# A change to a kernel

A Trainium2 kernel in raw Bass. Each change is traced through the code before it is run; then its result is given, and at the end why.

## The inputs

From the reference program:

~~~python
D_MODEL = 1024
BATCH = 1
SEQ = 512
DEPTH = 1
HEAD_DIM = 64
ROPE_THETA = 10000.0
RMS_EPS = 1e-6
NEG_INF = -1e30
Q_BLOCK = 64
A_HEADS = 8
IDX_HEADS = 8
IDX_DIM = 32
DSA_TOPK_MAX = 256
B_HEADS = 8
B_KV_HEADS = 2
B_GROUP = B_HEADS // B_KV_HEADS
CMP_LEN = 32
CMP_STRIDE = 16
CMP_HIDDEN = 128
SLC_LEN = 64
SLC_TOPN = 16
WINDOW = 512
N_GROUPS = 4
EXPERTS_PER_GROUP = 8
N_EXPERTS = N_GROUPS * EXPERTS_PER_GROUP
TOP_K_INNER = 2
D_EXPERT = 256
MOE_BLOCK = 256
IN_SPLITS = (A_HEADS * HEAD_DIM, HEAD_DIM, HEAD_DIM, IDX_HEADS * IDX_DIM, IDX_DIM, IDX_HEADS,
             B_HEADS * HEAD_DIM, 6 * B_KV_HEADS * HEAD_DIM, 3 * B_HEADS, D_MODEL, D_MODEL)
IN_WIDTH = sum(IN_SPLITS)
SPLIT_POINTS = tuple(int(v) for v in np.cumsum(IN_SPLITS)[:-1])
N_HEADS = 8
QK_NOPE_DIM = 128
QK_ROPE_DIM = 64
V_HEAD_DIM = 128
Q_LORA_RANK = 3 * D_MODEL // 8
KV_LORA_RANK = D_MODEL // 4
Q_BLOCK_2 = 128
CONV_CHANNELS = D_MODEL
CONV_WIDTH = 31
D_FF = 4 * D_MODEL
N_BRANCHES = 2
def setup_inputs(seed=0):
    out = dict(first_inputs(seed))
    for name, value in second_inputs(seed + 1).items():
        if name != "x":
            out[name + "_2"] = value
    for name, value in third_inputs(seed + 2).items():
        if name != "x":
            out[name + "_3"] = value
    return out
def setup_inputs(seed=0):
    import zlib
    import numpy as np
    out = dict(_drawn_inputs(seed))
    spreads = {}
    factors = {'b_group': 8.0, 'fox_bf_3': 4.84}
    for name, (base, spread) in spreads.items():
        noise = np.random.default_rng([zlib.crc32(name.encode()), seed]).standard_normal(out[name].shape)
        drawn = base * np.exp(spread * noise) if base else spread * noise
        out[name] = jnp.asarray(drawn.astype(out[name].dtype))
    for name, factor in factors.items():
        out[name] = (out[name] * factor).astype(out[name].dtype)
    return out
~~~

## The kernel

This version passes the check below. Parts that the changes do not touch are left out, as marked.

~~~python
from collections import deque
from contextlib import ExitStack
import numpy as np
import concourse.bass as bass
from concourse import mybir
ALU = mybir.AluOpType
ACT = mybir.ActivationFunctionType
F32 = mybir.dt.float32
F32R = mybir.dt.float32r
U32 = mybir.dt.uint32
I32 = mybir.dt.int32
AX = mybir.AxisListType.X
P = 128
L = 512
D = 1024
NT = 4
# ... lines 17 to 89 left out
        self.go, self.own, self.ends, self.name = engine, own, ends, name
# ... lines 91 to 95 left out
    def inc(self, signal, key=None, by=1):
        signal.n += by
        if key is not None:
            assert signal.at.get(key, signal.n) == signal.n, key
            signal.at[key] = signal.n
        self.last = (signal.sem, signal.n)
        return signal.sem, by
# ... lines 103 to 106 left out
class Slab:
    def __init__(self, slot, pieces, before):
        self.slot, self.pieces, self.before, self.freed, self.also = slot, pieces, before, None, []
class Norm:
    def __init__(self, tag, K, n, acc, ring, root, bank):
        self.tag, self.K, self.n, self.acc, self.ring, self.root, self.bank = tag, K, n, acc, ring, root, bank
    def square(self, k):
        return self.acc if k == 0 else self.ring[(k - 1) % len(self.ring)]
def build(nc, a, out):
    with ExitStack() as ctx:
        V, A, T = nc.vector, nc.scalar, nc.tensor
        def sb(name, shape, dt=F32):
            return ctx.enter_context(nc.sbuf_tensor(name, shape, dt))
        def signal(name):
            s = Signal(ctx.enter_context(nc.semaphore(name)))
            signals.append(s)
            return s
        signals = []
        KB = 1024
        RBASE = (nc.sbuf_base + 31) // 32 * 32
        sb("region", [P, 42 * KB + 8])
        def at(name, off, shape, dt=F32):
            return nc.alloc_sbuf_tensor_at(name, shape, dt, offset=RBASE + off)
        NSLOT = 4
        slots = [at(f"w{i}", 16 * KB * i, [P, 4096]) for i in range(NSLOT)]
        slots += [at(f"w{4 + i}", o, [P, 2048]) for i, o in enumerate((0, 8 * KB, 80 * KB, 80 * KB + 38400))]
        slots += [at(f"w{8 + i}", o, [P, n]) for i, (o, n) in enumerate(
            ((0, 2304), (9216, 2304), (18 * KB, 1024), (22 * KB, 1024), (26 * KB, 1024)))]
        slots += [at("w13", 64 * KB, [P, 4096])]
        slots += [at(f"w{14 + i}", (116 + 8 * i) * KB, [P, 2048]) for i in range(5)]
        pair = [(at(f"ws{i}h", o * KB, [P, 1024], F32R), at(f"ws{i}l", (o + 4) * KB, [P, 1024], F32R))
                for i, o in enumerate((48, 56, 160))]
        ps = [ctx.enter_context(nc.psum_tensor(f"ps{i}", [P, 512], F32)) for i in range(8)]
# ... lines 140 to 153 left out
        class Room:
            def __init__(self, base, size):
                self.base, self.size, self.top = base, size, 0
            def __call__(self, *shape):
                n = int(np.prod(shape))
# ... lines 159 to 161 left out
                return v.rearrange("p (a b) -> p a b", b=shape[1]) if len(shape) == 2 else v
        mm, tp = signal("s_mm"), signal("s_tp")
        ev, hi, own_a = signal("s_ev"), signal("s_hi"), signal("s_act")
        dv, lo, own_v = signal("s_dv"), signal("s_lo"), signal("s_dve")
        pl = signal("s_pl")
        own_p, own_s, own_t = signal("s_pool"), signal("s_sp"), signal("s_pe")
        land = [signal(f"s_land{i}") for i in range(len(slots))]
        in_con, in_rest, in_x, in_pos = signal("s_con"), signal("s_rest"), [signal(f"s_x{j}") for j in range(4)], signal("s_pos")
        in_sw, in_z = signal("s_sw"), [signal("s_z0"), signal("s_z1")]
        in_l, out_row = signal("s_l"), [signal(f"s_row{i}") for i in range(NT)]
# ... lines 172 to 187 left out
        slabs, in_slot = [], {}
        def slab(slot, pieces):
            slabs.append(Slab(slot, pieces, in_slot.get(slot)))
            in_slot[slot] = len(slabs) - 1
            return len(slabs) - 1
        def columns(slot, w, cols, K=8):
            n = sum(m for _, m in cols)
            pieces, off = [], 0
            for c0, m in cols:
                pieces.append((slots[slot][:, 0:K * n].rearrange("p (k n) -> p k n", k=K)[:, :, off:off + m],
                               w[:, c0:c0 + m].rearrange("(k p) n -> p k n", p=P)))
                off += m
            s = slab(slot, pieces)
            return s, slots[slot][:, 0:K * n].rearrange("p (k n) -> p k n", k=K)
        def landed(s):
            return land[slabs[s].slot](s)
        tiles, in_pair, next_pair, low_on_pool = [], {}, [0], set()
        def tile(s, v, K, ring=(0, 1, 2)):
            b = ring[next_pair[0] % len(ring)]
            next_pair[0] += 1
            tiles.append((s, v, K, b, in_pair.get(b)))
            in_pair[b] = len(tiles) - 1
        def stream(slot, w, cols, K=8, ring=(0, 1, 2)):
            s, v = columns(slot, w, cols, K)
            first = len(tiles)
            for c in range(0, sum(m for _, m in cols), P):
                tile(s, v[:, :, c:min(c + P, v.shape[2])], K, ring)
# ... lines 215 to 229 stand in the diff
                t = e.tile
                if t in low_on_pool:
# ... lines 232 to 238 stand in the diff
            return e.go
        def pe_tile(e, t, bank, src, arrived=None):
            e.wait_ge(*lo(("lo", t)))
            p, K = pair_of(t), tiles[t][2]
            for k in range(K):
                high, low = (s[k] if isinstance(s, list) else s[:, k, :] for s in src[0:2])
# ... lines 245 to 248 left out
                i = e.go.matmul(bank, p[1][:, k, :], high, start=False, stop=k == K - 1)
            i.then_inc(*e.inc(mm, ("tile", t)))
        def products(e, bank, pairs, key):
            n = len(pairs)
            for j, (lt, rt) in enumerate(pairs):
                i = e.go.matmul(bank, lt, rt, start=j == 0, stop=j == n - 1)
            i.then_inc(*e.inc(mm, key))
# ... lines 256 to 259 left out
        def products_at(e, items, key):
            for dst, lt, rt in items:
# ... lines 262 to 265 left out
        def turns(e, items, key):
            for dst, src in items:
                k = src.shape[0]
# ... lines 269 to 279 left out
        def pe_sum(e, N):
            e.wait_ge(*dv((N.tag, "add", N.K - 1)))
            products_at(e, [(N.bank[:, i:i + 1], N.acc[:, P * i:P * i + P], ones[:, 0:1]) for i in range(NT)], (N.tag, "sum"))
        def pe_sum_most(e, N):
            e.wait_ge(*dv((N.tag, "add", N.K - 2)))
            for i in range(NT):
                e.go.matmul(N.bank[:, i:i + 1], N.acc[:, P * i:P * i + P], ones[:, 0:1], start=i == 0, stop=False, skip_group_check=True)
        def pe_sum_last(e, N):
            e.wait_ge(*ev((N.tag, "sq", N.K - 1)))
            s = N.square(N.K - 1)
            for i in range(NT):
                m = e.go.matmul(N.bank[:, i:i + 1], s[:, P * i:P * i + P], ones[:, 0:1], start=False, stop=True, skip_group_check=True)
            m.then_inc(*e.inc(mm, (N.tag, "sum")))
        def act_root(e, N):
            e.wait_ge(*mm((N.tag, "sum")))
            e.wait_ge(*dv("eps"))
            e.go.activation(N.root, N.bank[:, 0:NT], ACT.Sqrt, bias=eps, scale=1.0 / N.n).then_inc(*e.inc(ev, (N.tag, "root")))
# ... lines 297 to 299 left out
        def pe_spread(e, N):
            e.wait_ge(*dv((N.tag, "recip")))
            items = []
            for i in range(NT):
                c = N.root[:, i:i + 1]
                items.append((N.bank[:, P * i:P * i + P], bass.AP(tensor=c.tensor, offset=c.offset, ap=[c.ap[0], [0, P]]), ident))
            products_at(e, items, (N.tag, "row"))
        def pe_gram(e, N, k, src):
            for i in range(NT):
                s = src[:, P * i:P * i + P]
                m = e.go.matmul(N.bank[:, P * i:P * i + P], s, s, start=k == 0 and i == 0, stop=k == N.K - 1 and i == NT - 1)
            m.then_inc(*e.inc(mm, (N.tag, "gram", k)))
        def dve_diagonal(e, N):
            def four(v):
                return v.rearrange("p (i n) -> p i n", i=NT)
            e.wait_ge(*mm((N.tag, "gram", N.K - 1)))
            every = bass.AP(tensor=ident.tensor, offset=ident.offset, ap=[ident.ap[0], [0, NT], *ident.ap[1:]])
# ... lines 317 to 319 left out
        def act_root_of(e, N):
            e.wait_ge(*dv((N.tag, "sum")))
            e.go.activation(N.root, N.root, ACT.Sqrt, bias=eps, scale=1.0 / N.n).then_inc(*e.inc(ev, (N.tag, "root")))
        def dve_row(e, N):
            e.wait_ge(*mm((N.tag, "row")))
        TWO = 2 * np.pi
# ... lines 326 to 328 left out
        def dve_angles(e, tag, w, pos, ang, kk):
# ... lines 330 to 332 left out
            for j, shift in ((0, 0.25), (1, 0.0)):
# ... lines 334 to 344 left out
                if shift:
                    e.go.tensor_scalar(dst, dst, float(np.pi / 2), None, ALU.add).then_inc(*e.inc(own_v))
# ... lines 347 to 354 left out
        def angle_rest(e, tag, w, j, shift, ang, kk):
# ... lines 356 to 362 left out
            if shift:
                e.go.tensor_scalar(dst, dst, float(np.pi / 2), None, ALU.add).then_inc(*e.inc(own_v))
# ... lines 365 to 373 left out
        w1 = a["w_in"]
        room = Room(arena, ARENA)
        qa, ka, va = room(4, 512), room(512), room(4, 64)
        qi, ki = room(2, 512), room(512)
        gi = room(4, 32)
        qbn, qbr = room(4, 512), room(4, 512)
        kcr, vcr = room(512), room(512)
        ksl, kwi = room(512), room(512)
        vsl, vwi = room(4, 128), room(4, 128)
# ... lines 383 to 387 left out
        mx8 = room(8)
        hid = room(2, 64)
        small_w = room(256)
        pe_b = room(2, 32)
        HP_A = 96
        hpE = pair_at("hpa", 16)
# ... lines 394 to 438 stand in the diff
        def raw_of(g):
            m = g - G_Q
            return qbn[:, m, :] if first[g][5] == "both" else tm[nth[g] % 4][:]
        def p1_sp(e):
            for j in range(4):
                e.go.dma_start(x[:, 2 * j:2 * j + 2, :], a["xT"][256 * j:256 * j + 256, :].rearrange("(k p) n -> p k n", p=P)
# ... lines 445 to 447 left out
            load_slabs(e, sA[1] + 1)
            e.go.dma_start(con[:, 256:NCONST], a["consts"][:, 256:NCONST]).then_inc(*e.inc(in_rest, "con", 16))
            src = a["positions"]
            e.go.dma_start(posi1, bass.AP(tensor=src.tensor, offset=src.offset, ap=[[0, P], [1, 512]])
                           ).then_inc(*e.inc(in_pos, 1, 16))
        def p1_act(e):
            e.tile_end = split_t[NG - 5]
# ... lines 455 to 463 left out
            for g in range(NG):
                kind, dst, b = first[g][5], first[g][6], ps[g % 4]
                if kind in ("rope", "rope32"):
                    e.wait_ge(*dv(("roped", nth[g] - 4)))
                if kind in ("rope", "rope32", "both"):
                    dst = raw_of(g)
                e.wait_ge(*p1_done(g)[0](p1_done(g)[1]))
# ... lines 471 to 479 stand in the diff
                    e.go.activation(dst, b[:], ACT.Copy, scale=f).then_inc(*e.inc(own_a))
                    e.wait_ge(*dv(("sw", r - 3) if r >= 3 else ("h1", 7)))
                    for q in range(4):
                        to, of = 32 * q, 32 * (q ^ 1)
                        e.go.activation(ps[5 + r % 3][to:to + 32, :], b[of:of + 32, :], ACT.Copy, scale=f if q % 2 else -f
                                        ).then_inc(*e.inc(ev if q == 3 else own_a, ("p1", g) if q == 3 else None))
                else:
                    e.go.activation(dst, b[:, 0:n], ACT.Copy).then_inc(*e.inc(ev, ("p1", g)))
                act_hi(e, p1_ahead(g))
                if g == NG - 2:
                    e.tile_end = gate_t[0]
                    act_hi(e, gate_t[0])
                if g == 1:
                    act_sines(e, "a1", 0)
                if g == G_VC:
                    for which, (raw, gr) in enumerate(((kcr, G_KC), (vcr, G_VC))):
                        e.wait_ge(*ev(("p1", gr)))
                        for q in range(2):
                            e.go.dma_start(z2[which][0:64, q, :], raw[64 * q:64 * q + 64, :]).then_inc(*e.inc(in_z[which], None, 16))
# ... lines 499 to 508 stand in the diff
            e.go.memset(eps, 1e-6).then_inc(*e.inc(dv, "eps"))
            for o, n in ((ZPE[0] - 480, 512), (ZPE[1], 32)):
                e.go.memset(arena[:, o:o + n], 0.0).then_inc(*e.inc(own_v))
            e.wait_ge(*in_x[0]("x"))
            for k in range(1, 8):
                dve_fold(e, n1, k)
            dve_recip(e, n1)
            dve_row(e, n1)
            e.wait_ge(*in_con("con"))
            for k in range(8):
                e.go.scalar_tensor_tensor(out=h[:, k, :], in0=x[:, k, :], scalar=vcol("norm_mix", k), in1=n1.bank[:],
                                          op0=ALU.mult, op1=ALU.mult).then_inc(*e.inc(dv, ("h1", k)))
# ... lines 521 to 531 left out
            def rope(g):
                r, dst = nth[g], first[g][6]
                narrow = first[g][5] == "rope32"
# ... lines 535 to 537 left out
                e.wait_ge(*(mm(("sw", r)) if narrow else ev(("p1", g))))
                e.go.tensor_tensor(s[:], ps[5 + r % 3][:], sin, ALU.mult).then_inc(*e.inc(dv, ("sw", r)))
                c = tm[r % 4][:]
                if first[g][5] == "both" and r >= 4:
# ... lines 542 to 545 left out
            for g in range(NG):
                if g + 1 < NG:
                    dve_lo(e, p1_ahead(g + 1))
                if g in nth:
                    rope(g)
                if g == 2:
                    e.wait_ge(*in_sw("sw"))
                    for which in range(2):
                        e.go.tensor_copy(zpe[which], small_w[:, 192 + 16 * which:208 + 16 * which]
                                         ).then_inc(*e.inc(dv, "zpe" if which else None))
                if g == 6:
                    dve_angles(e, "a1", 1, posf1[:], work[0], work[1])
            e.tile_end = gate_t[0]
            dve_lo(e, gate_t[0])
        def p1_pe(e):
# ... lines 561 to 563 left out
            def swap(g):
                r = nth[g]
                e.wait_ge(*in_rest("con"))
                e.wait_ge(*ev(("p1", g)))
                if r >= 3:
                    e.wait_ge(*dv(("sw", r - 3)))
                products(e, ps[5 + r % 3][:], [(sw32, raw_of(g))], ("sw", r))
            for g in range(NG):
                s, w, c, n, i, _, _ = first[g]
                if g >= 4:
                    e.wait_ge(*ev(("p1", g - 4)))
                if g in split_t:
                    pe_tile(e, split_t[g], ps[g % 4][:], hpE, (lambda k: dv(("hpE", k))) if g == 1 else None)
                else:
                    e.wait_ge(*landed(s))
                    for k in range(8):
                        e.wait_ge(*dv(("h1", k)))
                        if i is None:
                            j = e.go.matmul(ps[g % 4][:], w[:, k, c:c + n], h[:, k, :], start=k == 0, stop=k == 7)
                        else:
                            j = e.go.matmul(ps[g % 4][:, 0:n], h[:, k, P * i:P * i + P], w[:, k, c:c + n], start=k == 0, stop=k == 7)
# ... lines 585 to 598 stand in the diff
            e.go.dma_start(small_w[:, 0:64], a["w2_k"]).then_inc(*e.inc(in_sw, None, 16))
            e.go.dma_start(small_w[:, 64:128], a["w2_k"]).then_inc(*e.inc(in_sw, None, 16))
            e.go.dma_start(small_w[:, 128:192], a["w2_v"]).then_inc(*e.inc(in_sw, None, 16))
            e.go.dma_start(small_w[:, 192:208], a["pe_kT"]).then_inc(*e.inc(in_sw, None, 16))
            e.go.dma_start(small_w[:, 208:224], a["pe_vT"]).then_inc(*e.inc(in_sw, "sw", 16))
        def cmp_taps_pe(e):
            e.wait_ge(*dv("zpe"))
# ... lines 606 to 612 stand in the diff
        def cmp_pe(e):
            e.wait_ge(*ev(("hid", 1)))
            for which in range(2):
                for g in range(2):
                    hg = hid[:, which, 31 * g:31 * g + 31]
                    lt, rt = (small_w[:, 0:128], hg) if which == 0 else (hg, small_w[:, 128:192])
                    products(e, compressed(which, g), [(lt, rt)], ("cmp", which, g))
        def cmp_hidden_act(e):
            e.wait_ge(*mm(("taps", 1)))
# ... lines 622 to 629 stand in the diff
                for g in range(2):
                    dst = kc[:, g, 0:31] if which == 0 else vc[0:31, g, :]
                    e.go.activation(dst, compressed(which, g), ACT.Copy).then_inc(*e.inc(ev, ("cmp", which, g)))
        class Turns:
            def __init__(self, keys, on_dve, banks=(2, 3), taken=None):
                self.nth = {k: j for j, k in enumerate(keys)}
                self.keys, self.on_dve, self.banks, self.other = keys, on_dve, banks, taken or {}
# ... lines 637 to 648 left out
            def pe(self, e, key, items):
                self.wait(e, key)
                turns(e, items, key)
# ... lines 652 to 661 left out
        for i in range(NT):
            units1.append(("c", i, 0))
# ... lines 664 to 673 left out
        def scores_at(t):
            i, s = t // PER + 1, t % PER
            return [(i, s), (i, s + 1)] if s < 8 and s % 2 == 0 and i < NT else []
        kept_at = {last_of[4 * i + br] + 5: (i, br) for i in range(NT) for br in (2, 3)}
        def pv_of(u):
            return u if u % PER % 2 == 0 else u + 1
        def gate_col(u):
            kind, i, hh = units1[u]
            return ones[:, 0:1] if kind == "d" else gi[:, i, 8 * BRANCH[kind] + hh:8 * BRANCH[kind] + hh + 1]
# ... lines 683 to 687 left out
        for t in range(LAST):
# ... lines 689 to 694 left out
            for i, hh in scores_at(t):
                turn_keys.append(("sc", 8 * (i - 1) + hh))
# ... lines 697 to 701 left out
        turns1 = Turns(turn_keys, lambda k: dve1[k], (3, 4), taken1)
        G0 = len(slabs)
        sG, wG = columns(4, w1, [(2240, 256)])
        tile(sG, wG[:, :, 0:P], 8, (3,))
        tile(sG, wG[:, :, P:2 * P], 8, (0, 1))
        slabs[sG].freed = (lo, ("lo", len(tiles) - 1))
# ... lines 708 to 714 stand in the diff
            for part, t in enumerate(((0, 0, 1), (3, 4, 5))[m] if m < 2 else [6 * m - 5 + 2 * s for s in range(3)]):
                gate_at.setdefault(t, []).append((m, part))
        def gate_ends(t):
            return [m for m, part in gate_at.get(t, []) if part == 2]
        def mask1(i):
            return cm(0) if i == 0 else work[i % 2][:, 0:P * (i + 1)]
        def parts1(u):
            kind, i, hh = u
            if kind == "d":
                return half(qa, 64 * (hh % 2), hh // 2), half(ka, 64 * (hh % 2))
            return half(qbr, 64 * (hh // 4), hh % 4), half(ksl if kind == "s" else kwi, 64 * (hh // 4))
        def vs1(u, j):
            kind, i, hh = u
            if kind == "d":
                return va[:, j, :]
            return (vsl if kind == "s" else vwi)[:, j, 64 * (hh // 4):64 * (hh // 4) + 64]
        def bc(name, i, n):
            v = C(name)[:, 32 * i:32 * i + 31]
            return bass.AP(tensor=v.tensor, offset=v.offset, ap=[v.ap[0], [0, n], [1, 31]])
        def wide(v, n):
            return bass.AP(tensor=v.tensor, offset=v.offset, ap=[v.ap[0], [1, 8], [0, n]])
# ... lines 736 to 744 left out
        def att1_pe(e):
            for g in range(NG - 4, NG):
                e.wait_ge(*ev(("p1", g)))
            e.wait_ge(*dv(("roped", len(turned_) - 1)))
            for which in range(2):
                for g in range(2):
                    e.wait_ge(*ev(("cmp", which, g)))
            def score(t):
# ... lines 753 to 760 left out
                else:
                    q_, k_ = parts1(units1[t])
                    scores1.wait(e, ("u", t))
                    products(e, scores1.bank(("u", t))[:, 0:n], [(q_[:, P * i:P * i + P], k_[:, 0:n])], ("s", t))
            for t in range(LAST):
# ... lines 766 to 781 left out
                for m, part in gate_at.get(t, []):
                    if part == 0:
                        e.wait_ge(*lo(("lo", gate_t[m])))
                        e.wait_ge(*ev(("gate", m - 1)))
                    p = pair_of(gate_t[m])
                    for j in range(8 * part, 8 * part + 8):
                        k, w_ = divmod(j, 3)
                        g = e.go.matmul(ps[7][:], p[w_ // 2][:, k, :], hpE[w_ % 2][:, k, :], start=j == 0, stop=j == 23)
                    if part == 2:
                        g.then_inc(*e.inc(mm, ("tile", gate_t[m])))
# ... lines 792 to 817 left out
                for i, hh in scores_at(t):
                    key = ("sc", 8 * (i - 1) + hh)
                    p0, n = 32 * (hh % 4), P * (i + 1)
                    products(e, turns1.bank(key)[:, 0:n], [(qi[p0:p0 + 32, hh // 4, P * i:P * i + P], ki[p0:p0 + 32, 0:n])], key)
# ... lines 822 to 831 left out
        def att1_act(e):
            e.tile_end = gate_t[15]
            e.wait_ge(*dv(("roped", len(turned_) - 1)))
            for t in range(LAST):
# ... lines 836 to 854 left out
                for m in gate_ends(t):
                    e.wait_ge(*mm(("tile", gate_t[m])))
# ... lines 857 to 870 left out
        def att1_dve(e):
            e.tile_end = gate_t[15]
            side = side0 = sel = None
            for t in range(LAST):
# ... lines 875 to 931 left out
                if 0 <= t - 1 < NU and units1[t - 1][0] == "c":
# ... lines 933 to 941 left out
                    e.go.tensor_tensor(R[:, 0:8], R[:, 0:8], gi[:, i, 0:8], ALU.mult).then_inc(*e.inc(own_v))
# ... lines 943 to 973 left out
        def merge_pe(e, M, src, then=None, banks=None, begun=0):
            for what, m in M.order:
# ... lines 976 to 983 left out
                if m >= 3:
                    e.wait_ge(*dv((M.tag, "prod", m - 3)))
# ... lines 986 to 990 left out
        def merge_act(e, M, ready=None, then=None):
            for n, (what, m) in enumerate(M.order):
# ... lines 993 to 1000 left out
                if what == "gate":
# ... lines 1002 to 1006 left out
                    e.go.activation(tm[m % 3][:], ps[m % 3][:], ACT.Sigmoid).then_inc(*e.inc(ev, (M.tag, "sig", m)))
                elif then is not None:
                    then(m)
        def merge_dve(e, M, then=None, between=None):
            for n, (what, m) in enumerate(M.order):
# ... lines 1012 to 1030 left out
                i.then_inc(*e.inc(dv, (M.tag, "prod", m)))
# ... lines 1032 to 1053 left out
        for j, (c, w_) in enumerate(((0, "w_br_a"), (0, "w_br_b"), (1, "w_br_a"), (1, "w_br_b"))):
# ... lines 1055 to 1074 left out
        def mixE_act(e):
# ... lines 1076 to 1078 left out
            for w_ in range(2):
                for k in range(4):
                    e.wait_ge(*dv(("kept", NT - 1, 3 - w_)))
                    e.go.activation(brE[w_][0][k], brE[w_][2][:, k, :], ACT.Copy).then_inc(*e.inc(ev, ("brE", w_, k)))
            def sigmoid(m):
                e.wait_ge(*ev(("gate", m)))
                e.go.activation(gates1[m], gates1[m], ACT.Sigmoid).then_inc(*e.inc(ev, ("sgate", m)))
            def high(k):
                e.wait_ge(*dv(("mE", k)))
                e.wait_ge(*mm(("tile", gate_t[15])))
# ... lines 1089 to 1107 left out
        def mixE_dve(e):
# ... lines 1109 to 1114 left out
            for w_ in range(2):
                for k in range(4):
                    e.wait_ge(*ev(("brE", w_, k)))
                    e.go.tensor_tensor(brE[w_][1][k], brE[w_][2][:, k, :], brE[w_][0][k].bitcast(F32), ALU.subtract
                                       ).then_inc(*e.inc(dv, ("brE", w_, k)))
# ... lines 1120 to 1143 left out
        def mixE_pe(e):
            for br in (2, 3):
                e.wait_ge(*dv(("kept", NT - 1, br)))
            idle_products(e, ps[6], 3)
            for j in range(16):
                w_ = j % 2
# ... lines 1150 to 1194 left out
        def route_sp(e):
            e.wait_ge(*mm(("cmp", 1, 1)))
            e.wait_ge(*ev(("hid", 1)))
# ... lines 1198 to 1200 left out
            e.go.dma_start(lb[:, 0:4], bass.AP(tensor=bg.tensor, offset=bg.offset, ap=[[0, P], [1, 4]])).then_inc(*e.inc(in_l, None, 16))
            e.go.dma_start(lb[:, 4:36], bass.AP(tensor=be.tensor, offset=be.offset, ap=[[0, P], [1, 32]])).then_inc(*e.inc(in_l, "l", 16))
# ... lines 1203 to 1207 left out
        def tokens_sp(e):
            e.wait_ge(*dv(("yE", 15)))
            src = a["tokens"]
            e.go.dma_start(tokens, bass.AP(tensor=src.tensor, offset=src.offset, ap=[[0, P], [1, 512]])).then_inc(*e.inc(in_tok, "tok", 16))
        def route_pe(e):
# ... lines 1213 to 1220 left out
            def count(first):
                oh = (oh1 if first else oh2).rearrange("p i n -> p (i n)")
                e.wait_ge(*dv("oh1" if first else "oh2"))
# ... lines 1224 to 1227 left out
                r.then_inc(*e.inc(mm, "count1" if first else "count"))
# ... lines 1229 to 1238 left out
            def spread_columns(bank, v, key):
                items = []
# ... lines 1241 to 1247 left out
            e.wait_ge(*ev(("row", NT - 1, 1)))
# ... lines 1249 to 1258 left out
        def route_act(e):
# ... lines 1260 to 1263 left out
            e.go.activation(r2, ps[7][:, 0:4], ACT.Sqrt, bias=eps, scale=1.0 / D).then_inc(*e.inc(ev, ("n2", "root")))
# ... lines 1265 to 1277 left out
            for k in range(2):
                e.wait_ge(*mm(("slots", k)))
                e.go.activation(slot_of[k][:], ps[6 + k][:], ACT.Copy).then_inc(*e.inc(ev, ("slots", k)))
# ... lines 1281 to 1364 left out
        def place(e, bb):
            e.wait_ge(*in_tok("tok"))
            for k in range(2):
                e.wait_ge(*ev(("slots", k)))
# ... lines 1369 to 1396 left out
        GU_SLOT, DN_SLOT = (0, 1, 2, 3, 13), (14, 15, 16, 17, 18)
# ... lines 1398 to 1400 left out
        for h_, q in moe_order:
            w_, ring_, n = ((wgu, GU_SLOT, 4096), (wdn, DN_SLOT, 2048))[q]
# ... lines 1403 to 1412 left out
        def more_sp(e):
            for h_ in range(2 * NMAIN, 2 * NB):
# ... lines 1415 to 1417 left out
                for j, _ in moe_w[h_]:
                    s = slabs[j]
                    e.wait_ge(*slabs[s.before].freed[0](slabs[s.before].freed[1]))
# ... lines 1421 to 1436 left out
        def moe_pe(e, b0, b1, begun=None):
# ... lines 1438 to 1462 left out
            for bb in range(b0, b1):
# ... lines 1464 to 1471 left out
                if bb == 0:
                    extra = begun(e)
                    for k in range(2):
                        e.wait_ge(*ev(("slots", k)))
# ... lines 1476 to 1487 left out
        def moe_act(e, b0, b1):
# ... lines 1489 to 1503 left out
            for bb in range(b0, b1):
                e.wait_ge(*mm(("gu", bb)))
                e.wait_ge(*mm(("dn", bb - 2, 1)))
                e.go.activation(tm[bb % 2][:, 0:256], ps[2][:, 0:256], ACT.Silu).then_inc(*e.inc(ev, ("silu", bb)))
# ... lines 1508 to 1600 left out
        def back_act(e):
# ... lines 1602 to 1616 left out
            e.go.activation(col[:, 1:2], eps, ACT.Sqrt).then_inc(*e.inc(own_a))
# ... lines 1618 to 1620 left out
            e.go.activation(roots[1], n4.bank[:, 0:NT], ACT.Copy, scale=1.0 / D).then_inc(*e.inc(ev, "mean4"))
            act_hi(e, qk_t[4])
            e.wait_ge(*dv("mean4"))
            e.go.activation(r2, roots[1], ACT.Sqrt, bias=eps).then_inc(*e.inc(ev, "root4"))
# ... lines 1625 to 1692 left out
        slabs[s_kv].freed = (mm, ("vv", 7))
# ... lines 1694 to 1697 left out
            slabs[tiles[t][0]].freed = (pl, ("lo", t))
# ... lines 1699 to 1702 left out
        slabs[K0].before = max(moe_w[h_][0][0] for h_ in range(2 * NMAIN) if GU_SLOT[h_ % RING] == slabs[K0].slot)
# ... lines 1704 to 1714 left out
        def p2_pe(e):
            def part(g, w, v, k0, k1, arrived):
                t = qk_t[g]
                e.wait_ge(*(hi(("hi", t)) if w == 0 else lo(("lo", t))))
# ... lines 1719 to 1822 left out
        def conv_dve(e, n):
            for _ in range(n):
# ... lines 1825 to 1827 left out
                first, summed = shared(m), cv[:, 7, :]
# ... lines 1829 to 1931 left out
        def dealt(t):
            for j, end in enumerate(fill_end):
                if t < end:
                    first = fill_end[j - 1] if j else 0
# ... lines 1936 to 1954 left out
        def fill_pe(e, upto):
            while e.fill < upto:
                j, r = P2_FILL + e.fill // 24, e.fill % 24
                if r == 0:
                    e.wait_ge(*(pl if fill_t[j] in low_on_pool else lo)(("lo", fill_t[j])))
                    if j > P2_FILL:
                        e.wait_ge(*filled(j - 1))
                p, k, w_ = pair_of(fill_t[j]), r // 3, r % 3
# ... lines 1963 to 1970 left out
        def head2_pe(e, hh, part):
            w_, w = uq[hh // 4]
            bank = head_bank(hh, part)
            if part == "qr":
# ... lines 1975 to 1977 left out
                e.wait_ge(*landed(w_))
# ... lines 1979 to 1995 left out
        def head2_act(e, hh, part):
# ... lines 1997 to 2002 left out
            if part == "qr":
                e.wait_ge(*mm(("s2", 4 * (hh - 3) + 3)))
                e.go.activation(roped_pair(hh), bank[:], ACT.Copy, scale=-SC2).then_inc(*e.inc(own_a))
                e.wait_ge(*(dv(("qr", hh - 2)) if hh else dv("kr")))
                for q in range(4):
                    to, of = 32 * q, 32 * (q ^ 1)
                    e.go.activation(tm[7][to:to + 32, :], bank[of:of + 32, :], ACT.Copy, scale=-SC2 if q % 2 else SC2
                                    ).then_inc(*e.inc(ev if q == 3 else own_a, ("qr", hh) if q == 3 else None))
# ... lines 2011 to 2115 left out
        def att2_pool(e):
            for t in range(STEPS2):
# ... lines 2118 to 2121 left out
                for j in fills_at(t):
                    if j + 2 < 16:
                        u = fill_t[j + 2]
                        e.wait_ge(*hi(("hi", u)))
                        p = pair_of(u)
                        e.go.tensor_tensor(p[1], tiles[u][1], p[0].bitcast(F32), ALU.subtract).then_inc(*e.inc(pl, ("lo", u)))
# ... lines 2128 to 2175 left out
        def ln_act(e, m):
# ... lines 2177 to 2182 left out
            if m == 7:
                for k in range(8):
                    e.wait_ge(*dv(("cvn", k)))
                    e.go.activation(cv[:, k, :], cv[:, k, :], ACT.Silu, bias=vcol("conv_ln_b_2", k)).then_inc(*e.inc(ev, ("cvs", k)))
# ... lines 2187 to 2286 left out
        def mixN_pe(e):
            banks = [ev(("e2", NU2 - 2)), ev(("e2", NU2 - 1)), turns2.taken(("t2", NU2 - 1)), ev(("vv", 7)), ev(("oT", 7)), filled(15)]
            merge_pe(e, mN[0], hpN, lambda m: ln_pe(e, m), banks, 1)
            for m in range(5, 8):
                e.wait_ge(*ev(("mNa", "sig", m)))
                e.wait_ge(*dv(("mNa", "prod", m)))
# ... lines 2293 to 2443 left out
        slabs[s].freed = (lo, ("lo", tG))
# ... lines 2445 to 2470 left out
        def gates_pe(e):
# ... lines 2472 to 2481 left out
            e.wait_ge(*lo(("lo", tG)))
# ... lines 2483 to 2493 left out
        def gates_act(e):
# ... lines 2495 to 2508 left out
            e.go.activation(e_[0:12, :], tm[0][0:12, :], ACT.Abs).then_inc(*e.inc(own_a))
            e.wait_ge(*e.last)
            e.go.activation(e_[0:12, :], e_[0:12, :], ACT.Exp, scale=-1.0).then_inc(*e.inc(own_a))
            act_hi(e, tG + 3)
            e.wait_ge(*e.last)
            e.go.activation(e_[0:12, :], e_[0:12, :], ACT.Ln, bias=1.0).then_inc(*e.inc(ev, "zln"))
# ... lines 2515 to 2527 left out
            for q in range(4):
                b = hb3[1][:, q, :]
                e.wait_ge(*dv(("M", "cv", 0, q)))
                e.go.activation(b, b, ACT.Silu).then_inc(*e.inc(ev, ("M", "silu", 0, q)))
# ... lines 2532 to 2656 left out
        def gz_portion(e, j, first_):
            if first_ == 0:
                e.wait_ge(*lo(("lo", gz_t[j])))
                e.wait_ge(*(SM.took(SM.evicted[j - 2]) if j < 2 else dv(("M", "w", 14))))
            p = pair_of(gz_t[j])
            for n in range(first_, first_ + 8):
                k, w_ = divmod(n, 3)
# ... lines 2664 to 2739 left out
        def ml_act(e):
            def exp(t):
                if 0 <= t < 16:
# ... lines 2743 to 2745 left out
                    e.go.activation(w[:, 0:n], w[:, 0:n], ACT.Exp, bias=cols3[:, i, hh:hh + 1], scale=-1.0).then_inc(*e.inc(ev, ("M", "e", t)))
            def silu(hh, m):
                b = hb3[(hh + 1) % 2][:, m, :]
                e.wait_ge(*dv(("M", "cv", hh, m)))
                e.go.activation(b, b, ACT.Silu).then_inc(*e.inc(ev, ("M", "silu", hh, m)))
# ... lines 2751 to 2858 left out
        def gz_act(e):
            for j, t in enumerate(gz_t):
# ... lines 2861 to 2863 left out
                e.go.activation(tm[j % 3][:], gz_bank(j)[:], ACT.Sigmoid if j % 4 < 2 else ACT.Silu).then_inc(*e.inc(ev, ("gz", j)))
                if j == 3:
                    e.go.activation(pick[:], ident[:, 4:12], ACT.Copy).then_inc(*e.inc(own_a))
# ... lines 2867 to 2894 left out
        def fox_pe(e):
            for m in range(5, 8):
                e.wait_ge(*ev(("m3a", "sig", m)))
                e.wait_ge(*dv(("m3a", "prod", m)))
# ... lines 2899 to 2946 left out
        def fox_act(e):
            for t in range(-1, NF):
                if 0 <= t < 32:
# ... lines 2950 to 2952 left out
                    e.go.activation(w[:, 0:n], w[:, 0:n], ACT.Exp, bias=m[:, 0:1], scale=-1.0, accum_out=m[:, 2:3]).then_inc(*e.inc(ev, ("F", "e", t)))
# ... lines 2954 to 3027 left out
        def pool_pe(e):
            e.wait_ge(*in_cw("pw"))
            for m in range(5, 8):
                e.wait_ge(*ev(("m3b", "sig", m)))
                e.wait_ge(*dv(("m3b", "prod", m)))
# ... lines 3033 to 3049 left out
        def pool_act(e):
            for g in range(4):
                for q in range(4):
                    j, k = 4 * g + q, 2 * g + q - 2
                    act_hi(e, pool_t[g][q] + 2)
                    if q >= 2:
                        e.wait_ge(*mm(("tile", pool_t[g][q])))
                        e.wait_ge(*dv(("yP", k - 4)))
                        e.go.activation(tm[k % 4][:], ps[j % 3][:], ACT.Silu).then_inc(*e.inc(ev, ("pu", j)))
# ... lines 3059 to 3094 left out
        def mix3_pe(e, n, banks):
            for w_ in banks:
                e.wait_ge(*w_)
# ... lines 3098 to 3134 left out
        def load_slabs(e, upto):
            while e.tile < upto:
                s = slabs[e.tile]
                if s.before is not None:
                    e.wait_ge(*slabs[s.before].freed[0](slabs[s.before].freed[1]))
# ... lines 3140 to 3303 left out
~~~

## The check

Each version is built for the chip and then run in the instruction-level simulator with its race detector on. The run must end, and the outputs must be finite and agree with the reference within bounds. A version can fail by a data race, a semaphore race, a deadlock, NaN or inf, wrong values, a read of memory that it has not written, or a refusal by the build. The simulator fills memory that was never written with NaN and refuses most reads of bytes that still belong to an earlier tile.

## Change 1, to the kernel above

~~~diff
--- before.py
+++ after.py
@@ -215,15 +215,18 @@
             slabs[s].freed = (lo, ("lo", len(tiles) - 1))
             return list(range(first, len(tiles)))
         def pair_of(t):
-            K, n = tiles[t][2], tiles[t][1].shape[2]
+            K, n = tiles[t][2], int(np.prod(tiles[t][1].shape[2:]))
             return [b[:, 0:K * n].rearrange("p (k n) -> p k n", k=K) for b in pair[tiles[t][3]]]
+        def as_source(p, t):
+            v = tiles[t][1]
+            return p if len(v.shape) == 3 else p.rearrange("p k (r n) -> p k r n", r=v.shape[2])
         def act_hi(e, upto):
             while e.tile <= min(upto, e.tile_end):
                 t = e.tile
                 e.wait_ge(*landed(tiles[t][0]))
                 if tiles[t][4] is not None:
                     e.wait_ge(*mm(("tile", tiles[t][4])))
-                A_(e).activation(pair_of(t)[0], tiles[t][1], ACT.Copy).then_inc(*e.inc(hi, ("hi", t)))
+                A_(e).activation(as_source(pair_of(t)[0], t), tiles[t][1], ACT.Copy).then_inc(*e.inc(hi, ("hi", t)))
                 e.tile += 1
         def dve_lo(e, upto):
             while e.tile <= min(upto, e.tile_end):
@@ -232,7 +235,7 @@
                     e.tile += 1
                     continue
                 e.wait_ge(*hi(("hi", t)))
-                p = pair_of(t)
+                p = [as_source(p_, t) for p_ in pair_of(t)]
                 e.go.tensor_tensor(p[1], tiles[t][1], p[0].bitcast(F32), ALU.subtract).then_inc(*e.inc(lo, ("lo", t)))
                 e.tile += 1
         def A_(e):
@@ -394,45 +397,45 @@
         pair.extend((at(f"wp{j}h", 80 * KB + 4 * 14336 + 8 * KB * j, [P, 1024], F32R),
                      at(f"wp{j}l", 80 * KB + 4 * 14336 + 8 * KB * j + 4 * KB, [P, 1024], F32R)) for j in range(2))
         sA, wA = zip(*[columns(4 + j, w1, [(256 * j, 256)]) for j in range(2)])
-        sD, wD = columns(3, w1, [(1448, 512)])
-        cmp_v = [slots[0][:, 2048 * j:2048 * j + 2048].rearrange("p (t n) -> p t n", n=P) for j in range(2)]
-        sT = slab(0, [(v_, a[n_].rearrange("(t p) n -> p t n", p=P)) for v_, n_ in zip(cmp_v, ("w1_k", "w1_v"))])
-        sB, wB = columns(3, w1, [(512, 64), (512, 64), (576, 64), (640, 256)])
+        sD, wD = columns(3, w1, [(1448, 384)])
         sC, wC = columns(0, w1, [(936 + 64 * m + 256 * g, 64) for m in range(4) for g in range(2)])
-        sE, wE = columns(3, w1, [(1960, 280), (928, 8), (896, 32), (896, 32), (896, 32), (896, 32)])
+        cmp_v = [slots[3][:, 2048 * j:2048 * j + 2048].rearrange("p (t n) -> p t n", n=P) for j in range(2)]
+        sT = slab(3, [(v_, a[n_].rearrange("(t p) n -> p t n", p=P)) for v_, n_ in zip(cmp_v, ("w1_k", "w1_v"))])
+        sB, wB = columns(0, w1, [(512, 64), (512, 64), (640, 256)])
+        sE, wE = columns(3, w1, [(1832, 128), (2088, 152), (928, 8), (576, 64), (1960, 128), (896, 32)])
         first = [(sA[m // 2], wA[m // 2], P * (m % 2), P, None, "rope", qa[:, m, :]) for m in range(4)]
         first += [(sD, wD, 0, P, None, "copy", kcr), (sD, wD, 128, P, None, "copy", vcr)]
         first += [(sD, wD, 256, P, None, "rope", ksl)]
-        first += [(sD, wD, 384, P, i, "copy", vsl[:, i, :]) for i in range(NT)]
-        first += [(sB, wB, 0, P, None, "rope", ka)]
-        first += [(sB, wB, 192 + P * m, P, None, "rope32", qi[:, m, :]) for m in range(2)]
-        first += [(sB, wB, 128, 64, i, "copy", va[:, i, :]) for i in range(NT)]
         G_Q = len(first)
         first += [(sC, wC, P * m, P, None, "both", qbr[:, m, :]) for m in range(4)]
-        first += [(sE, wE, 288, P, None, "rope32", ki), (sE, wE, 0, P, None, "rope", kwi)]
-        first += [(sE, wE, 128, 160, i, "gates", vwi[:, i, :]) for i in range(NT)]
+        first += [(sB, wB, 0, P, None, "rope", ka)]
+        first += [(sB, wB, 128 + P * m, P, None, "rope32", qi[:, m, :]) for m in range(2)]
+        G_KI = len(first)
+        first += [(sE, wE, 480, P, None, "rope32", ki), (sE, wE, 352, P, None, "rope", kwi)]
+        first += [(sE, wE, 0, 352, i, "gates", None) for i in range(NT)]
         NG = len(first)
-        G_KC, G_VC, G_VSL = 4, 5, 10
+        G_KC, G_VC, G_TAPS = 4, 5, G_Q + 3
         turned_ = [g for g in range(NG) if first[g][5] in ("rope", "rope32", "both")]
         nth = {g: r for r, g in enumerate(turned_)}
         split_t = {}
         for g in range(1, NG):
             if first[g][4] is None:
-                tile(first[g][0], first[g][1][:, :, first[g][2]:first[g][2] + P], 8, (3, 4))
+                v = first[g][1][:, :, first[g][2]:first[g][2] + (32 if g == G_KI else P)]
+                if g == G_KI:
+                    v = bass.AP(tensor=v.tensor, offset=v.offset, ap=[v.ap[0], v.ap[1], [0, 4], v.ap[2]])
+                tile(first[g][0], v, 8, (3, 4))
                 split_t[g] = len(tiles) - 1
         next_pair[0] = 0
         def p1_done(g):
             return (mm, ("tile", split_t[g])) if g in split_t else (mm, ("p1", g))
         def p1_ahead(g):
-            if g < G_VSL:
-                return min(g + 1, split_t[6])
-            return max([t for g_, t in split_t.items() if g_ <= g], default=-1) + 2
-        for s_, w_ in ((sD, G_VSL), (sB, G_Q - 1), (sE, NG - 1)):
-            slabs[s_].freed = p1_done(w_)
+            return min(g + 1, split_t[NG - 5])
+        for s_, w_ in ((sD, G_Q - 1), (sC, G_Q + 3), (sB, G_KI - 1)):
+            slabs[s_].freed = (lo, ("lo", split_t[w_]))
+        slabs[sE].freed = p1_done(NG - 1)
         slabs[sA[0]].freed = (mm, ("tile", split_t[1]))
         slabs[sA[1]].freed = (lo, ("lo", split_t[3]))
-        slabs[sT].also += [slabs[j].freed for j in sA]
-        slabs[sC].freed = (lo, ("lo", split_t[G_Q + 3]))
+        slabs[sC].also += [slabs[j].freed for j in sA]
         slabs[sT].freed = (mm, ("taps", 1))
         n1 = Norm("n1", 8, D, tm[0], tm[1:3], roots[0], ps[7])
         posi1, posf1 = tm[4][:].bitcast(I32), tm[5]
@@ -471,9 +474,11 @@
                 n = first[g][3] if first[g][4] is not None else 512
                 if kind == "gates":
                     i = first[g][4]
-                    e.go.activation(dst, b[:, 0:128], ACT.Copy).then_inc(*e.inc(own_a))
-                    e.go.activation(gi[:, i, 24:32], b[:, 152:160], ACT.Copy).then_inc(*e.inc(own_a))
-                    e.go.activation(gi[:, i, 0:24], b[:, 128:152], ACT.Sigmoid).then_inc(*e.inc(ev, ("p1", g)))
+                    e.go.activation(vsl[:, i, :], b[:, 0:128], ACT.Copy).then_inc(*e.inc(own_a))
+                    e.go.activation(vwi[:, i, :], b[:, 128:256], ACT.Copy).then_inc(*e.inc(own_a))
+                    e.go.activation(gi[:, i, 24:32], b[:, 280:288], ACT.Copy).then_inc(*e.inc(own_a))
+                    e.go.activation(va[:, i, :], b[:, 288:352], ACT.Copy).then_inc(*e.inc(own_a))
+                    e.go.activation(gi[:, i, 0:24], b[:, 256:280], ACT.Sigmoid).then_inc(*e.inc(ev, ("p1", g)))
                 elif kind in ("rope", "both"):
                     f = -0.125 if g < 4 or kind == "both" else 1.0
                     r = nth[g]
@@ -499,10 +504,10 @@
                             e.go.dma_start(z2[which][64:128, q, 0:511], raw[64 * q:64 * q + 64, 1:512]
                                            ).then_inc(*e.inc(in_z[which], ("z", q), 16))
                     e.last = ev(("p1", g))
-                if g == G_VSL:
+                if g == G_TAPS:
                     act_sines(e, "a1", 1)
                     cmp_hidden_act(e)
-                if g == G_VSL + 1:
+                if g == G_TAPS + 1:
                     cmp_act(e)
         def p1_dve(e):
             e.tile_end = split_t[NG - 5]
@@ -585,14 +590,14 @@
                     j.then_inc(*e.inc(mm, ("p1", g)))
                 if g and first[g - 1][5] == "rope32":
                     swap(g - 1)
-                if g == G_VSL:
+                if g == G_TAPS:
                     cmp_taps_pe(e)
-                if g == G_VSL + 1:
+                if g == G_TAPS + 1:
                     cmp_pe(e)
         def taps(Z, t):
             v = arena[:, ZPE[Z] - 480 + t:ZPE[Z] - 479 + t]
-            return bass.AP(tensor=v.tensor, offset=v.offset, ap=[v.ap[0], [512, 3], [16, 31]])
-        ZPE = (12224, 13280)
+            return bass.AP(tensor=v.tensor, offset=v.offset, ap=[v.ap[0], [512, 3], [16, 32]])
+        ZPE = (12208, 13264)
         z2 = [arena[:, o + 32:o + 1056].rearrange("p (g n) -> p g n", g=2) for o in ZPE]
         zpe = [arena[:, o:o + 32].rearrange("p (t two) -> p t two", two=2)[:, :, 0] for o in ZPE]
         def cmp_sp(e):
@@ -606,7 +611,7 @@
             e.wait_ge(*landed(sT))
             for which in range(2):
                 e.wait_ge(*in_z[which](("z", 1)))
-                products(e, ps[4][:, 96 * which:96 * which + 93], [(cmp_v[which][:, t, :], taps(which, 2 * t)) for t in range(16)],
+                products(e, ps[4][:, 96 * which:96 * which + 96], [(cmp_v[which][:, t, :], taps(which, 2 * t)) for t in range(16)],
                          ("taps", which))
         def compressed(which, g):
             return ps[4][:, 192 + 32 * g:223 + 32 * g] if which == 0 else ps[4][0:31, 256 + 64 * g:320 + 64 * g]
@@ -622,8 +627,9 @@
             for which in range(2):
                 e.go.activation(pe_b[:, which, 0:1], ps[4][:, 96 * which + 30:96 * which + 31], ACT.Copy).then_inc(*e.inc(own_a))
                 e.wait_ge(*e.last)
-                e.go.activation(hid[:, which, 0:62], ps[4][:, 96 * which + 31:96 * which + 93], ACT.Silu, bias=pe_b[:, which, 0:1]
-                                ).then_inc(*e.inc(ev, ("hid", which)))
+                e.go.activation(hid[:, which, 0:62].rearrange("p (g n) -> p g n", g=2),
+                                ps[4][:, 96 * which + 32:96 * which + 96].rearrange("p (g n) -> p g n", g=2)[:, :, 0:31],
+                                ACT.Silu, bias=pe_b[:, which, 0:1]).then_inc(*e.inc(ev, ("hid", which)))
         def cmp_act(e):
             e.wait_ge(*mm(("cmp", 1, 1)))
             for which in range(2):
@@ -708,7 +714,7 @@
         gate_t = [len(tiles) - 2, len(tiles) - 1]
         gate_t += [t for c in range(1, 8) for t in stream(4 + c % 2, w1, [(2240 + 256 * c, 256)], ring=(0, 1))]
         for j in (0, 1):
-            slabs[tiles[gate_t[2 * j]][0]].also.append(slabs[sC].freed)
+            slabs[tiles[gate_t[2 * j]][0]].also.append(slabs[sB].freed)
         gates1 = ([h[:, m, :] for m in range(8)] + [kcr, vcr] + [tabs[:, j, :] for j in range(4)] + [qi[:, j, :] for j in range(2)])
         gate_at = {}
         for m in range(16):
~~~

### Trace

1. Hunks, in order.
 - `pair_of`, `as_source`, `act_hi`, `dve_lo`: a tile may now have a 4-D source (8, r, n).
 - Slab table: sD becomes 384 columns; slot 0 holds sA, sC, sB; slot 3 holds sD, sT, sE. vsl, vwi, gates and va share one 352-column matmul. ki is a 32-column broadcast tile. `freed`/`also` are rewritten and `p1_ahead` becomes `min(g + 1, split_t[NG - 5])`.
 - `p1_act`: five evictions per gates group.
 - `G_TAPS` replaces `G_VSL` in `p1_act` and `p1_pe`.
 - `taps`: `[16, 31]` becomes `[16, 32]`; ZPE moves from (12224, 13280) to (12208, 13264).
 - Tap outputs are 96 wide in ps[4]; `hid` is read in two groups of 31.
 - Gate slabs wait on `slabs[sB].freed`.

2. 4-D tile. For ki, v.ap is [p],[512,8],[0,4],[1,32], so `np.prod(shape[2:])` = 128 and `p k (r n)` with r=4 gives [P,8,4,32], matching source and destination on ACT and on DVE (source, high and low). `pe_tile` still takes `[:, k, :]` of 128. The result repeats the 32 index columns four times, which is what the four `(896, 32)` pieces gave. Legal.

3. Column offsets. sD: 1448 kc, 1576 vc, 1704 ksl. sE: 0 vsl (1832), 128 vwi (2088), 256 gates (2216), 280 the eight of 928, 288 va (576), 352 kwi (1960), 480 ki (896); total 512, 4096 floats, filling slot 3. The evictions use 0:128, 128:256, 256:280, 280:288 and 288:352, which agree. N=352 fits a 512-column bank. sB: ka 0, qi 128 and 256, total 384.

4. Indices. 0-3 qa, 4-6 sD, G_Q=7, 7-10 qb, 11 ka, 12-13 qi, G_KI=14 ki, 15 kwi, 16-19 gates, NG=20. If no tile precedes these, split_t[g]=g-1. G_TAPS=10.

5. Slot reuse. sC overwrites sA's bytes and gets both sA `freed` through `also`. sT waits `lo` of split_t[6], the last reader of sD. sB waits `lo` of split_t[10]; sE waits ("taps",1). `lo` waits `hi`, so both readers of a slab tile are finished. Gate slabs in slots 4 and 5 overlap slot 0 and wait for sB's last `lo`. The body of `load_slabs` that uses `also` is left out; its form is unchanged.

6. Is there a cycle around the taps? ACT at g=9 runs `act_hi(10)`, which needs sB, which needs lo tile 9. DVE does lo tile 9 at its g=7, after hi tile 9, which ACT issued at g=8. sT needs only lo tile 5. PE after g=10 waits zpe, sT and z; ACT at g=10 does hi 11 (sB, already landable) and then waits for the taps. sE is requested after the taps, and its first tile 13 is wanted by ACT at g=12. No cycle in these waits. Where `cmp_sp` stands among SP's slab loads is not printed, and DVE at g=2 needs its data; that cannot be settled.

7. Rope rings. For g=11, r=9, ACT waits roped 5 (g=7), already issued. For g=12, r=10, PE's swap after g=13 waits sw 7 (g=9). For g=15, r=13, ACT waits sw 10 (g=12), and that rope needs the swap made after g=13. These orders run forward.

8. Late vsl/va. `att1_pe` waits `("p1", g)` for g in NG-4..NG-1. Those increments sit on the last of the five ACT instructions of each group, and ACT is a strict FIFO, so the earlier evictions are covered.

9. PSUM taps. Outputs occupy 0:96 and 96:192, and `compressed` begins at 192. Column 30 of group 0 reads ZPE+t, the pe values; group 1 column 0 reads ZPE+32+t, the start of z2. hid reads 32..62 and 64..94. Kept columns are right.

10. What do the new columns 31 read? Group 0: ZPE+16+t, t=0,2..30, so up to ZPE+46: zpe area then z2. Group 1: ZPE+32+496+t, spilling into z2 group 1, which is written. Group 2: ZPE+544+496+t = ZPE+1040+t, up to ZPE+1070, while z2 ends at ZPE+1056.
 For which=0 that is 13248..13278; the part past 13264 is ZPE[1]+0..14, zeroed by `(ZPE[1], 32)` and filled by the pe copy before `dv("zpe")`.
 For which=1 it is 14304..14334; z2[1] is now 13296..14320, so t=16..30 reads 14320..14334.

11. Who writes arena 14320..14335? The old z2[1] ended at 14336, and its DMAs covered those bytes. Now the z2 DMAs stop at 14320. The memsets, `((ZPE[0] - 480, 512), (ZPE[1], 32))`, cover 11728..12240 and 13264..13296. Printed slots over the arena, w6, w7 and w14 onward, are filled later or lie elsewhere. The pairs at 80 KB + 4*14336 start just past it. The address stays inside the arena if ARENA is 14336, which the pair base suggests; the definition is left out. No printed line writes these bytes.

12. Does it matter that column 95 is unused? The element 511 gap on partitions 64..127 is at an odd offset and is never read, since t and 16n are even. The tail, however, is read on all 128 partitions by the last eight products of ("taps",1). The resulting NaN stays in ps[4] column 191, and no eviction takes it, so the outputs would not show it. The read itself is of never-written SBUF, and the check counts that as a failure. The memset of the equally unused group 0 columns is the kind of fill this tail lacks.

13. Does the 16-element shift hit a neighbour? The memset now starts at 11728. The rooms printed up to vwi total 11648 elements; the following allocations are left out, so an overlap cannot be shown.

14. Weighing. Slots, columns, rope order and evictions close. The fault with printed evidence is the uninitialised tail read at 14320..14334, on every schedule. A left-out writer, or a simulator that tolerates a discarded NaN column, would let it pass. The forecast is a read of unwritten memory, met first at the second taps product.

Verdict before the run: it reads memory that it has not written, or goes out of bounds (chance of passing: 42 in 100).

### Result

The version read memory that it had not written, or went out of bounds.

~~~text
RuntimeError: Attempt to read data for sbuf tensor arena_76 (id: 72) accessed memory that's partially uninitialized
~~~

## Trying a fix

Steps 10 to 12 found this fault: the "partially uninitialized" read of `arena_76` fits column 31 of group 2 for `which=1`, elements 14320 to 14334, beyond `z2[1]`. Likely no left-out line writes them; filling that tail keeps the 32-wide taps.

~~~diff
--- before.py
+++ after.py
@@ -513,5 +513,5 @@
             e.tile_end = split_t[NG - 5]
             e.go.memset(eps, 1e-6).then_inc(*e.inc(dv, "eps"))
-            for o, n in ((ZPE[0] - 480, 512), (ZPE[1], 32)):
+            for o, n in ((ZPE[0] - 480, 512), (ZPE[1], 32), (ZPE[1] + 1056, 16)):
                 e.go.memset(arena[:, o:o + n], 0.0).then_inc(*e.inc(own_v))
             e.wait_ge(*in_x[0]("x"))
~~~

The third memset covers 14320 to 14336, touches neither `z2` nor its DMAs, and precedes the copy that signals `zpe`, for which `cmp_taps_pe` waits. The previous layout already used these elements, so the space should fit. Remaining risks are a left-out user of the tail, the arena shift, or a race in the rearranged slabs that the first error hid. The traced waits favour a pass. Chance of passing: 77 in 100.

The patched version passed the check.

The run confirms that the unfilled tail was the only fault the check met; the patched version was not run on a chip. The memset gives the read a writer, at the cost of one more 16-element Vector instruction, and keeps the whole change. It leaves the outputs as they would be, since the column is discarded, so it only satisfies the check and repairs no wrong result. Narrowing the last group in `taps` to 31 columns would be another place, giving up the even 32-wide groups. The try marked as likely that no left-out line writes the tail; the pass with this one line added bears out that none had written all of it before the read.

## Why change 1 failed

The rule, from the check's text: a version can fail by a read of memory that it has not written; for a matmul operand such as this one that holds whatever becomes of the value. Before the change `[16, 31]` ended the last group at `ZPE + 1054`, inside `z2`, which reached `ZPE + 1056`, so every element that the last group read had a writer. By the code, only the checker objects: `hid` reads ps[4] up to column 190 and `compressed` starts at 192.

The trace in hindsight. Steps 10 to 12 decided it: the tail arithmetic, the missing writer and the discarded column all recount correctly.

Step 1 is false in "slot 0 holds sA": `columns(4 + j, ...)` puts the two sA slabs in slots 4 and 5, which lie over the bytes of slot 0, as step 5 takes them.

Step 11 is false in "its DMAs covered those bytes": for partitions 64..127 the old copy wrote `0:511`, so element 14335 had no DMA there; the rest of 14320..14335 was covered. Step 14's "at the second taps product" holds only if it means the second `products` call, `("taps", 1)`; within that call the first reader is the ninth product. Step 13 is too broad in "the following allocations are left out": `mx8`, `hid`, `small_w` and `pe_b` are printed after the left-out lines, though where they start is not.

The message names only the tensor, not the elements; together with the pass of the patched version it settles that no left-out line had written the whole tail before the read, and that the simulator refuses such a read even for a discarded column. Step 11's ARENA size was inferred; steps 5, 6 and 13 stopped at left-out lines. The patched version, with the same slots and shift, met no failure there.

To carry over. When an access pattern is padded to a rounder count, compute the last address of every group, for every base, and find its writer, even where the extra column is discarded.
